# A change to a kernel

A Trainium2 kernel in raw Bass. Each change is traced through the code before it is run; then its result is given, and at the end why.

## The inputs

From the reference program:

~~~python
D_MODEL = 1024
BATCH = 1
SEQ = 256
DEPTH = 4
N_MIXERS = 3
N_MLA_LAYERS = (DEPTH + 2) // 3
N_SWA_LAYERS = (DEPTH + 1) // 3
N_FOX_LAYERS = DEPTH // 3
BLOCK = 128
NEG_INF = -1e30
RMS_EPS = 1e-6
LN_EPS = 1e-5
DEEPNORM_ALPHA = (2 * DEPTH) ** 0.25
DEEPNORM_BETA = (8 * DEPTH) ** -0.25
MLA_HEADS = 16
MLA_NOPE_DIM = 64
MLA_ROPE_DIM = 32
MLA_V_DIM = 64
MLA_Q_RANK = 384
MLA_KV_RANK = 256
ROPE_THETA = 10000.0
MLA_WIDTH = MLA_HEADS * MLA_V_DIM
MLA_IN = MLA_Q_RANK + MLA_KV_RANK + MLA_ROPE_DIM + MLA_WIDTH
SWA_Q_HEADS = 16
SWA_KV_HEADS = 4
SWA_GROUP = SWA_Q_HEADS // SWA_KV_HEADS
SWA_HEAD_DIM = 64
WINDOW = 128
SWA_WIDTH = SWA_Q_HEADS * SWA_HEAD_DIM
SWA_KV_WIDTH = SWA_KV_HEADS * SWA_HEAD_DIM
SWA_IN = 2 * SWA_WIDTH + 2 * SWA_KV_WIDTH
FOX_HEADS = 16
FOX_HEAD_DIM = 64
FOX_WIDTH = FOX_HEADS * FOX_HEAD_DIM
FOX_IN = 4 * FOX_WIDTH + FOX_HEADS
DEPTH_2 = 1
POOL_WINDOWS = (2, 4, 8, 16)
POOL_GROUPS = len(POOL_WINDOWS)
POOL_WIDTH = D_MODEL // 2
EPS = 1e-6
def setup_inputs(seed=0):
    out = dict(first_inputs(seed))
    for name, value in second_inputs(seed + 1).items():
        if name != "x":
            out[name + "_2"] = value
    return out
def setup_inputs(seed=0):
    import zlib
    import numpy as np
    out = dict(_drawn_inputs(seed))
    spreads = {}
    factors = {'mla_q_norm': 8.0,
     'mla_kv_norm': 8.0,
     'swa_sinks': 8.0,
     'b_ada_2': 4.449,
     'norm_mix_g_2': 8.0,
     'pool_scale_2': 3.227,
     'norm_ffn_g_2': 23.878,
     'norm_final_g_2': 7.813}
    for name, (base, spread) in spreads.items():
        noise = np.random.default_rng([zlib.crc32(name.encode()), seed]).standard_normal(out[name].shape)
        drawn = base * np.exp(spread * noise) if base else spread * noise
        out[name] = jnp.asarray(drawn.astype(out[name].dtype))
    for name, factor in factors.items():
        out[name] = (out[name] * factor).astype(out[name].dtype)
    return out
~~~

## The kernel

This version passes the check below. Parts that the changes do not touch are left out, as marked.

~~~python
import concourse.bass as bass
import numpy as np
from concourse import mybir
from contextlib import ExitStack
F32 = mybir.dt.float32
F32R = mybir.dt.float32r
U32 = mybir.dt.uint32
BF16 = mybir.dt.bfloat16
ALU = mybir.AluOpType
ACT = mybir.ActivationFunctionType
AX = mybir.AxisListType
P = 128
S = 256
B = S // P
D = 1024
KD = D // P
DEPTH = 4
ALPHA = float((2 * DEPTH) ** 0.25)
# ... lines 19 to 21 left out
HEADS = 16
HD = 64
Q_RANK, KV_RANK, ROPE = 384, 256, 32
MLA_DK = HD + ROPE
MLA_IN = Q_RANK + KV_RANK + ROPE + D
LATENT = Q_RANK + KV_RANK
MLA_GATE = LATENT + ROPE
# ... lines 29 to 31 left out
MOBA_HEADS = 8
AW = MOBA_HEADS * HD
# ... lines 34 to 37 left out
GT = 4
NKEYS = 128
TOPK = 16
HK = PEER_HEADS * TOPK
COLS = 512
CK = 4
CHUNK = CK * COLS
PIECE = CHUNK // 2
PACE = 15
PK = CK // 2
RAW = 2
# ... lines 49 to 54 stand in the diff
KEPT = [("ident", P), ("iota", NKEYS), ("zeros", P)]
TABLES = KEPT + [("causal", 384), ("dist", 384), ("ones", S),
                 ("mcos", 32), ("msin", 32), ("bcos", 16), ("bsin", 16), ("headrow", HEADS)]
KEPT_W = sum(n for _, n in KEPT)
TABLE_W = sum(n for _, n in TABLES)
# ... lines 60 to 63 left out
def tables():
# ... lines 65 to 73 left out
    parts = {
        "ident": np.eye(P), "causal": np.concatenate([own, zero, own], 1),
        "dist": np.concatenate([i - j - own, i - j + WINDOW - prev, i - j - own], 1),
        "iota": np.broadcast_to(j, (P, P)), "ones": np.ones((P, S)),
# ... lines 78 to 88 left out
def pool_bands():
    out = np.zeros((PG, S, S), np.float32)
    for g, w in enumerate(POOL_WINDOWS):
        for t in range(S):
            lo = max(t + 1 - w, 0)
            out[g, lo:t + 1, t] = np.float32(1.0) / np.float32(min(t + 1, w))
            out[g, t, t] -= 1.0
    return np.ascontiguousarray(out.reshape(PG, B, P, S).transpose(2, 1, 0, 3)).reshape(P, B * PG * S)
class Unit:
    def __init__(self, plan, kind, dst, how, ktiles=KD, cols=COLS, pieces=0, k0=0, col0=0, tiles=4, width=P, pair=None):
        self.kind, self.dst, self.how = kind, dst, how
# ... lines 100 to 102 left out
        self.pair = self.n % PAIRS if pair is None else pair
        same = [u for u in plan if u.pair == self.pair]
        self.before = same[-1] if same else None
        last = plan[-1].count if plan else {"act": 0, "dve": 0}
        self.count = dict(last)
        self.pieces_done = (plan[-1].pieces_done if plan else 0) + pieces
        self.fulls = (plan[-1].fulls if plan else 0) + (pieces == 0)
        self.part_count = []
        for engine, _ in how:
# ... lines 112 to 121 left out
def build(nc, x_in, stream, table_in, bands_in, ln_in, mla_norm_in, sinks_in, wf_in, bf_in, c_in, bada_in, g2_in,
          pool_w_in, pool_scale_in, aug_in, keys_in, x_spill, mod_rows, out):
    n_chunks = stream.shape[0]
    with ExitStack() as ctx:
        def sb(name, shape, dt=F32):
            return ctx.enter_context(nc.sbuf_tensor(name, shape, dt))
        def sem(name):
            return ctx.enter_context(nc.semaphore(name))
# ... lines 130 to 134 left out
        arena = sb("arena", [P, ARENA])
# ... lines 136 to 152 left out
        banks = ctx.enter_context(nc.psum_tensor("banks", [P, 8, COLS], F32))
# ... lines 154 to 174 left out
        mla = dict(h=cut(0, B, MLA_IN), q=cut(3392, B, HEADS * MLA_DK), kv=cut(6464, B, HEADS * 2 * HD),
                   k=cut(10560, B, HEADS * MLA_DK), qT=cut(13632, HEADS, S), kT=cut(17728, HEADS, S),
                   o=cut(10560, B, D), tmp=cut(27200, 4, HEADS, 16), g=cut(28224, LATENT))
        attn = dict(qT=cut(0, KD, S), kT=cut(2048, KD, S), v=cut(4096, B, D), gate=cut(6144, B, D),
# ... lines 179 to 182 left out
        moba = dict(mod=cut(0, 6, D), h=cut(6144, B, D), u=cut(8192, B, AW), q=cut(9216, B, AW), k=cut(10240, B, AW),
# ... lines 184 to 231 left out
        layers = []
        for l in range(DEPTH):
            kind = ("mla", "swa", "fox")[l % 3]
            L = dict(kind=kind, l=l)
            L["xT"] = split_turn_units(KD)
            if kind == "mla":
                L["w_in"] = token_units(mla["h"], MLA_IN)
                L["cT"] = split_turn_units(5)
                L["q_up"] = token_units(mla["q"], HEADS * MLA_DK, ktiles=3, pieces=2)
                L["kv_up"] = [Unit(plan, "token", [heads_of(b, c, c + COLS // P) for b in range(B)], HEADS2, pieces=1, ktiles=2, k0=3)
                              for c in range(0, HEADS, COLS // P)]
                L["kT"] = turn_units(mla["kT"], HEADS, MLA_DK)
                L["qT"] = turn_units(mla["qT"], HEADS, MLA_DK)
                L["late"] = L["qT"][2:]
                L["oT"] = split_turn_units(KD)
            elif kind == "swa":
                L["q"] = feature_units(attn["qT"], KD, [("act", "scaled"), ("dve", "scaled")])
                L["kv"] = [Unit(plan, "mixed", [attn["kT"][:, 0:2], attn["v"][:, :, 0:256]], COPY2, pieces=4)]
                L["gate"] = token_units(attn["gate"], D, SILU2)
                L["late"] = L["gate"]
                L["oT"] = split_turn_units(KD)
            else:
                L["q"] = feature_units(attn["qT"], KD)
                L["f"] = [Unit(plan, "own", [forget[:, 0]], [("dve", "add_bias")])]
                L["k"] = feature_units(attn["kT"], KD)
                L["v"] = token_units(attn["v"], D)
                L["gate"] = token_units(attn["gate"], D, SILU2)
                L["late"] = L["gate"]
                L["oT"] = split_turn_units(KD)
            L["chunks"] = (plan[-1].pieces_done - (layers[-1]["out"][-1].pieces_done if layers else 0)) // 2
# ... lines 262 to 264 left out
            L["ada"] = ada_units()
            layers.append(L)
        M = dict(kind="moba", l=DEPTH)
        M["hT"] = split_turn_units(KD)
        M["u"] = token_units(moba["u"], AW)
        M["q"] = token_units(moba["q"], AW)
        M["k"] = token_units(moba["k"], AW)
        M["v"] = token_units(moba["v"], AW)
        def pool_mix():
            return [Unit(plan, "own", [(0, 2), (2, 4)], [("both", "pool_scale")] * 2)]
        def gate_units(lo, hi):
            return [Unit(plan, "token", [moba["gates"][:, b, c:c + COLS] for b in range(B)], SIGM2, pieces=4) for c in range(lo, hi, COLS)]
        M["gates"] = gate_units(0, 2 * COLS)
        M["qT"] = turn_units(moba["qT"], 4)
        M["kT"] = turn_units(moba["kT"], 4)
        M["diffT"] = [Unit(plan, "own", [moba["diffT"][:, 0:2], moba["diffT"][:, 2:4]], COPY2)]
        M["gates"] += gate_units(2 * COLS, 4 * COLS)
        M["mixT"] = pool_mix()
        M["pool"] = [Unit(plan, "token", [moba["m"][:, b, c * COLS:(c + 1) * COLS] for b in range(B)], [("dve", "gate_pool")] * 2,
                          ktiles=4, pieces=2, col0=c) for c in range(2)]
        M["oT"] = split_turn_units(4, t_at=4)
        M["attn"] = [Unit(plan, "token", [moba["m"][:, b, c * COLS:(c + 1) * COLS] for b in range(B)], [("dve", "gate_attn")] * 2,
# ... lines 287 to 295 left out
        kept_loaded = sem("kept_loaded")
        x_loaded, tables_loaded, ln_loaded, norm_loaded = sem("x_loaded"), sem("tables_loaded"), sem("ln_loaded"), sem("norm_loaded")
        spilled, keys_loaded, end_loaded = sem("spilled"), sem("keys_loaded"), sem("end_loaded")
        piece_hi, piece_lo, hidden_hi, hidden_lo = sem("piece_hi"), sem("piece_lo"), sem("hidden_hi"), sem("hidden_lo")
        fox_loaded, moba_loaded, g2_loaded = sem("fox_loaded"), sem("moba_loaded"), sem("g2_loaded")
        piece_landed = [sem(f"piece_landed{s}") for s in range(RAW * CK // PK)]
        piece_used, unit_full = sem("piece_used"), sem("unit_full")
        evac_act, evac_dve = sem("evac_act"), sem("evac_dve")
        x_ready, x_half, h_half = sem("x_ready"), sem("x_half"), sem("h_half")
        ln_used = sem("ln_used")
        dve_order, act_order = sem("dve_order"), sem("act_order")
        var_ready, dev_ready = sem("var_ready"), sem("dev_ready")
        squares_ready, latent_ready, gate_silu = sem("squares_ready"), sem("latent_ready"), sem("gate_silu")
        q_roped, k_roped, k_built = sem("q_roped"), sem("k_roped"), sem("k_built")
# ... lines 310 to 316 stand in the diff
        bada_loaded, sum_cleared, ada_used = sem("bada_loaded"), sem("sum_cleared"), sem("ada_used")
        ada_summed = sem("ada_summed")
        c_silu, h_ready, merged_ready = sem("c_silu"), sem("h_ready"), sem("merged_ready")
        eps_ready = sem("eps_ready")
        shifted_ready, exp_ready, pick_ready = sem("shifted_ready"), sem("exp_ready"), sem("pick_ready")
        a_taken = sem("a_taken")
        wf_split = sem("wf_split")
        key_matched = sem("key_matched")
        hot_ready, g_full, g_taken = sem("hot_ready"), sem("g_full"), sem("g_taken")
        rms_ready, stored = sem("rms_ready"), sem("stored")
        evac_sem = {"act": evac_act, "dve": evac_dve}
        def wait_full(eng, unit):
            if unit.pieces:
                eng.wait_ge(piece_used, unit.pieces_done)
            else:
                eng.wait_ge(unit_full, unit.fulls)
        def wait_put(eng, units):
            for e in ("act", "dve"):
                counts = [part[e] for u in units for part in u.part_count if e in part]
                if counts:
                    eng.wait_ge(evac_sem[e], max(counts))
# ... lines 338 to 340 left out
        ADA_CHUNKS = ADA_UNITS * KD // CK
        ADA_LANDED = 16 * DEPTH * ADA_CHUNKS // RAW
        n_pieces = 2 * (n_chunks - DEPTH * ADA_CHUNKS)
        FIRST_U = n_pieces - 2 * NKEYS
        FIRST_V = n_pieces - NKEYS
        HALF = NKEYS // 2
        @block.sync
        def _(sp):
# ... lines 349 to 351 left out
            for L in layers:
# ... lines 353 to 372 left out
            with sp.Fori(at // RAW, n_chunks // RAW) as turn:
                for s in range(RAW):
                    for half in range(2):
                        sp.wait_ge(piece_lo, 2 * RAW * turn - 2 * RAW + 2 * s + half + 1 - 2 * DEPTH * ADA_CHUNKS)
# ... lines 377 to 381 left out
            sp.wait_ge(stored, 16 * B)
        @block.gpsimd
        def _(pool):
            def load(dst, src, signal):
                pool.dma_start(dst, src).then_inc(signal, 16)
# ... lines 387 to 392 stand in the diff
                x1, x2 = q[:, :, HD:HD + 16], q[:, :, HD + 16:]
                cos, sin = (const(name)[:, 16 * b:16 * b + 16].unsqueeze(1).broadcast_to([P, HEADS, 16]) for name in ("mcos", "msin"))
                tmp = [mla["tmp"][:, t] for t in range(4)]
                if turned[0]:
                    pool.wait_ge(queries_turned, turned[0])
                pool.tensor_tensor(tmp[0], x1, cos, ALU.mult)
                pool.tensor_tensor(tmp[1], x2, sin, ALU.mult)
                pool.tensor_tensor(tmp[2], x2, cos, ALU.mult)
                pool.tensor_tensor(tmp[3], x1, sin, ALU.mult).then_inc(queries_turned, 1)
# ... lines 402 to 407 left out
            load(mla["g"], rows(mla_norm_in[0]), norm_loaded)
# ... lines 409 to 412 left out
            for l in range(DEPTH):
# ... lines 414 to 420 left out
                if layers[l]["kind"] == "fox":
# ... lines 422 to 429 left out
                    own = const("causal")[:, 0:P].unsqueeze(1).broadcast_to([P, HEADS, P])
                    for part in (0, 2):
                        pool.tensor_tensor(forget_mask[:, :, part], forget_mask[:, :, part], own, ALU.add).then_inc(f_masked, 1)
                if layers[l]["kind"] == "mla":
                    pool.wait_ge(tables_loaded, 16)
                    pool.wait_ge(k_roped, l // 3 + 1)
                    wait_put(pool, layers[l]["q_up"])
# ... lines 437 to 444 stand in the diff
                    load(moba["ps"], pool_scale_in, moba_loaded)
                for i in range(ADA_UNITS):
                    n = ADA_UNITS * l + i
                    wait_put(pool, [layers[l]["ada"][i // 2]])
                    pool.dma_start(mod_rows[:, n * COLS:(n + 1) * COLS], ada_sum[i][0:1]).then_inc(mod_stored, 16)
                if l < DEPTH - 1:
                    pool.wait_ge(ln_used, l + 1)
                    load(ln_gb.rearrange("p a n -> p (a n)"), rows(ln_in[l + 1]), ln_loaded)
                if l == DEPTH - 2:
                    load(mla["g"], rows(mla_norm_in[1]), norm_loaded)
            pool.wait_ge(ln_used, DEPTH)
            load(moba["bands"].rearrange("p a b n -> p (a b n)"), bands_in, moba_loaded)
            pool.wait_ge(mod_stored, 16 * DEPTH * ADA_UNITS)
            load(moba["mod"][:, 3:6].rearrange("p a n -> p (a n)"), rows(mod_rows[0, 3 * D:]), mod_loaded)
# ... lines 459 to 462 left out
            pool.wait_ge(x_ready, DEPTH + 1)
# ... lines 464 to 470 left out
        def _(pe):
            piece = [0]
            def bank_free(unit):
                if unit.before is not None and unit.pair < PAIRS:
# ... lines 475 to 486 left out
            def project(unit, late=()):
# ... lines 488 to 490 left out
                for _ in range(unit.pieces):
# ... lines 492 to 494 left out
                    for kt in range(min(PK, unit.ktiles - k)):
                        first, last = k == 0, k == unit.ktiles - 1
                        a = unit.k0 + k
                        if unit.kind == "token":
# ... lines 499 to 501 left out
                        elif unit.kind == "feature":
# ... lines 503 to 516 left out
            def turn(unit, src):
                bank_free(unit)
                for t in range(unit.tiles):
                    for b in range(B):
                        c = (unit.col0 + t) * unit.width
                        mm = pe.transpose(bank_of(unit, t // 2)[0:unit.width, (t % 2) * S + b * P:(t % 2) * S + (b + 1) * P],
                                          src[:, b, c:c + unit.width], ident)
# ... lines 524 to 544 left out
            def ada_rows(l):
                pe.wait_ge(ada_summed, ADA_UNITS * (l + 1))
                pe.wait_ge(out_taken, heads_done[0])
# ... lines 548 to 575 left out
            def attention(heads, q, k, v, ada=0, late=(), beside=()):
                g0 = heads_done[0]
                def turn_probs(h):
                    g = g0 + h
                    pe.wait_ge(probs_ready, g + 1)
                    if g >= 1:
                        pe.wait_ge(probsT_ready, g)
                    for c in range(3):
                        mm = pe.transpose(banks[:, 6, c * P:(c + 1) * P], probs[:, g % 2, c * P:(c + 1) * P], ident)
                    mm.then_inc(probsT_full, 1)
                def outputs(h):
                    g = g0 + h
                    pe.wait_ge(probsT_ready, g + 1)
                    if g >= 1:
                        pe.wait_ge(out_taken, g)
                    o = banks[:, 7, 0:2 * HD]
                    pt = probsT[:, g % 2]
                    pe.matmul(o[:, 0:HD], pt[:, 0:P], v(h, 0), start=True, stop=True, skip_group_check=True)
                    pe.matmul(o[:, HD:2 * HD], pt[:, P:2 * P], v(h, 0), start=False, stop=False, skip_group_check=True)
                    pe.matmul(o[:, HD:2 * HD], pt[:, 2 * P:3 * P], v(h, 1), start=False, stop=True,
                              skip_group_check=True).then_inc(out_full, 1)
                for i in range(heads + 2):
                    if ada and i == 0:
                        wait_put(pe, late[:1])
                        ada_chunk(0)
                    if beside and i == 2:
                        wait_put(pe, late)
                    if i != 1 and max(i + 1, 2) < heads:
                        scores(max(i + 1, 2), q, k)
                    if ada and i == 5:
                        wait_put(pe, late)
                    if i % 2 == 1 and 2 <= i // 2 <= ada:
                        ada_chunk(i // 2 - 1)
                    if 1 <= i <= heads:
                        turn_probs(i - 1)
                    if i >= 2:
                        outputs(i - 2)
                    if 0 <= i - 2 < 4 * len(beside):
                        project_half(beside[(i - 2) // 4], (i - 2) % 4)
                heads_done[0] += heads
            pe.wait_ge(x_loaded, 16)
            pe.wait_ge(kept_loaded, 16)
            for L in layers:
# ... lines 619 to 624 left out
                if L["kind"] == "mla":
# ... lines 626 to 628 left out
                    for u in L["cT"]:
                        turn(u, mla["h"])
# ... lines 631 to 634 left out
                    for u, ready in zip(L["kT"], L["kv_up"]):
                        wait_put(pe, [ready])
                        turn(u, mla["k"])
                    pe.wait_ge(q_roped, l // 3 + 1)
                    for u in L["qT"][:2]:
                        turn(u, mla["q"])
                    wait_put(pe, L["kT"] + L["qT"][:1])
                    queries, keys = lambda h: mla["qT"][0:MLA_DK, h], lambda h: mla["kT"][0:MLA_DK, h]
                    first_scores(queries, keys)
                    for u in L["qT"][2:]:
                        turn(u, mla["q"])
                    wait_put(pe, L["qT"][1:2])
                    attention(HEADS, queries, keys, lambda h, b: mla["kv"][:, b, 2 * HD * h + HD:2 * HD * (h + 1)],
                              ada=ADA_CHUNKS, late=L["late"])
                    o = mla["o"]
                elif L["kind"] == "swa":
                    for i, u in enumerate(L["q"] + L["kv"] + L["gate"][:1]):
# ... lines 652 to 655 left out
                    queries = lambda h: attn["qT"][half(h):half(h) + HD, h // 8 * 4 + h % 4]
                    keys = lambda h: attn["kT"][half(h):half(h) + HD, h // 8]
                    first_scores(queries, keys)
                    project(L["gate"][1])
                    attention(HEADS, queries, keys,
                              lambda h, b: attn["v"][:, b, HD * (h // SWA_GROUP):HD * (h // SWA_GROUP + 1)],
                              ada=ADA_CHUNKS, late=L["late"])
                    o = attn["o"]
                else:
# ... lines 665 to 673 left out
                    for u in L["k"] + L["v"] + L["gate"][:1]:
                        project(u)
                    wait_put(pe, L["q"] + L["k"] + L["v"])
                    queries = lambda h: attn["qT"][HD * (h % 2):HD * (h % 2 + 1), h // 2]
                    keys = lambda h: attn["kT"][HD * (h % 2):HD * (h % 2 + 1), h // 2]
                    first_scores(queries, keys)
                    project(L["gate"][1])
                    attention(HEADS, queries, keys, lambda h, b: attn["v"][:, b, HD * h:HD * (h + 1)],
                              ada=ADA_CHUNKS, late=L["late"])
# ... lines 683 to 689 stand in the diff
                    project(u, L["oT"][1:] if i == 0 else ())
                ada_rows(l)
            for c, u in enumerate(M["hT"]):
                pe.wait_ge(h_half, c + 1)
                turn(u, moba["h"])
# ... lines 695 to 698 left out
            for u in M["qT"]:
                turn(u, moba["q"])
            pe.wait_ge(k_built, 3)
            for u in M["kT"]:
                turn(u, moba["k"])
# ... lines 704 to 707 left out
            for g in range(PG):
                for b in range(B):
                    mm = pe.matmul(bank_of(unit, g // 2)[:, (g % 2) * S:(g % 2 + 1) * S], moba["u"][:, b, g * P:(g + 1) * P],
                                   moba["bands"][:, b, g], start=(g % 2 == 0 and b == 0), stop=(b == B - 1), skip_group_check=True)
# ... lines 712 to 714 left out
            queries = lambda h: moba["qT"][HD * (h % 2):HD * (h % 2 + 1), h // 2]
            keys = lambda h: moba["kT"][HD * (h % 2):HD * (h % 2 + 1), h // 2]
# ... lines 717 to 721 left out
            for g in range(PG):
                mm = pe.matmul(bank_of(unit, g // 2)[:, (g % 2) * S:(g % 2 + 1) * S], moba["pw"][:, g], moba["diffT"][:, g],
# ... lines 724 to 726 left out
            attention(MOBA_HEADS, queries, keys, lambda h, b: moba["v"][:, b, HD * h:HD * (h + 1)], late=M["mixT"], beside=M["pool"])
            pe.wait_ge(out_taken, heads_done[0])
            for u in M["oT"]:
                turn(u, moba["o"])
            wait_put(pe, M["oT"])
            for u in M["attn"]:
                project(u)
            pe.wait_ge(merged_ready, 1)
            for u in M["mT"]:
                turn(u, moba["m"])
# ... lines 737 to 756 left out
            def first_table(j, s):
# ... lines 758 to 760 left out
                for k in range(KD):
                    mm = parts_product(banks[:, s, 0:S], [x[:, k] for x in w], [xT_hi[:, k], xT_lo[:, k]], k == 0, k == KD - 1)
                mm.then_inc(piece_used, 1)
            def gates(m, s):
                pe.wait_ge(hot_ready, m + s + 1)
                pe.wait_ge(g_taken, m + s + 1)
                for t in range(GT):
                    for part in range(3):
                        mm = pe.matmul(banks[:, 4 + s % 2, t * HALF:(t + 1) * HALF], hot2[:, s % 2, t // 2, :, t % 2], hot1[:, s % 2, part, t // 2, :, t % 2],
# ... lines 770 to 785 left out
            pe.wait_ge(out_taken, heads_done[0])
# ... lines 787 to 806 left out
        def _(act):
# ... lines 808 to 816 left out
            def split_ahead(pieces):
                while done[0] < pieces + RING:
                    if done[0] >= RING:
                        act.wait_ge(piece_used, done[0] - RING + 1)
                    earlier = sum(done[0] >= L["out"][0].pieces_done - L["out"][0].pieces + RING for L in layers)
                    split_piece(done[0] // RING * RING, done[0] % RING, earlier * ADA_LANDED // DEPTH)
                    done[0] += 1
# ... lines 824 to 827 left out
            def evacuate_only(unit):
                for part, (engine, how) in enumerate(unit.how):
# ... lines 830 to 835 left out
                    if how == "keys_values":
                        src = bank_of(unit, part).rearrange("p (h d) -> p h d", d=2 * HD)
                        act.activation(dst[0], src[:, :, 0:HD], ACT.Copy)
                        act.activation(dst[1], src[:, :, HD:], ACT.Copy).then_inc(evac_act, 1)
                        continue
                    if how == "pool_scale":
                        act.wait_ge(moba_loaded, 48)
                        for t in range(2):
                            ins = act.activation(xT_hi[:, dst[0] + t], bank_of(unit, part)[:, t * S:(t + 1) * S], ACT.Copy,
                                                 scale=moba["ps"][:, dst[0] + t:dst[0] + t + 1])
# ... lines 846 to 848 left out
                    src = bank_of(unit, part)[0:dst.shape[0], 0:n]
                    if len(dst.shape) == 3:
                        src = src.rearrange("p (a n) -> p a n", a=dst.shape[1])
                    if how == "scaled":
                        act.activation(dst, src, ACT.Copy, scale=HD ** -0.5).then_inc(evac_act, 1)
                        continue
                    fn = {"copy": ACT.Copy, "split": ACT.Copy, "silu": ACT.Silu, "sigmoid": ACT.Sigmoid}[how]
                    act.activation(dst, src, fn).then_inc(evac_act, 1)
            heads_done = [0]
            def attention(heads, kind, last_gate=None, mix=None, beside=()):
                g0 = heads_done[0]
                before = beside[0].pieces_done - beside[0].pieces if beside else 0
                for i in range(heads + 1):
                    if i < heads:
                        g = g0 + i
                        act.wait_ge(max_ready, g + 1)
                        if g >= 2:
                            act.wait_ge(probsT_full, g - 1)
                        if g >= 4:
                            act.wait_ge(out_taken, g - 3)
                        if kind == "swa":
                            act.activation(sink_exp[:, g % 4], neg_max[:, g % 4], ACT.Exp, bias=sink[:, i:i + 1])
                        for b, (lo, hi) in enumerate(((0, P), (P, 3 * P))):
                            ins = act.activation(probs[:, g % 2, lo:hi], s_sb[:, g % 2, lo:hi], ACT.Exp,
                                                 bias=neg_max[:, g % 4, b:b + 1], accum_out=row_sum[:, g % 4, b:b + 1])
                        ins.then_inc(probs_ready, 1)
                    if i >= 1:
                        g = g0 + i - 1
                        act.wait_ge(probsT_full, g + 1)
                        if g >= 2:
                            act.wait_ge(out_full, g - 1)
                        act.activation(probsT[:, g % 2], banks[:, 6, 0:384], ACT.Copy).then_inc(probsT_ready, 1)
                    if i == 2 and last_gate is not None:
                        split_ahead(last_gate.pieces_done)
                    if i == 0 and mix is not None:
                        evacuate_only(mix)
                        split_ahead(mix.pieces_done)
                    if beside and i >= 4 and i % 2 == 0:
                        split_ahead(before + i // 2 - 1)
                heads_done[0] += heads
            def deviation(n, scale, eps, src):
                act.wait_ge(var_ready, n)
                act.activation(small[:, 0:B], src, ACT.Sqrt, bias=small[:, eps:eps + 1], scale=scale).then_inc(dev_ready, 1)
# ... lines 892 to 895 left out
            for L in layers:
# ... lines 897 to 900 left out
                if L["kind"] == "mla":
# ... lines 902 to 909 left out
                    act.activation(small[:, 14:16], small[:, 10:12], ACT.Sqrt, bias=small[:, 5:6],
                                   scale=1.0 / KV_RANK).then_inc(squares_ready, 1)
# ... lines 912 to 917 left out
                    ins.then_inc(gate_silu, 1)
# ... lines 919 to 952 left out
            def mean_square(x):
# ... lines 954 to 958 left out
                act.activation(small[:, 0:B], small[:, 8:8 + B], ACT.Sqrt, bias=small[:, 5:6], scale=1.0 / D).then_inc(dev_ready, 1)
            act.wait_ge(x_ready, DEPTH)
# ... lines 961 to 971 left out
            act.wait_ge(x_ready, DEPTH + 1)
# ... lines 973 to 1015 left out
            act.wait_ge(x_ready, DEPTH + 2)
            for b in range(B):
                link(act.activation(y_end[:, b], x_end[:, b], ACT.Square, accum_out=small[:, 8 + b:9 + b]))
            act.activation(small[:, 0:B], small[:, 8:8 + B], ACT.Sqrt, bias=small[:, 5:6], scale=1.0 / D).then_inc(dev_ready, 1)
        @block.vector
        def _(dve):
# ... lines 1022 to 1039 left out
            def split_ahead(pieces):
                while done[0] < pieces + RING:
                    split_next()
            def evacuate(unit):
                split_ahead(unit.pieces_done - 1)
                evacuate_only(unit)
                split_ahead(unit.pieces_done)
            def evacuate_only(unit):
                for part, (engine, how) in enumerate(unit.how):
# ... lines 1049 to 1053 left out
                    if engine == "both":
                        dve.wait_ge(evac_act, unit.part_count[part]["act"])
                        lo, hi = dst
                        if how == "split":
                            ins = dve.tensor_tensor(xT_lo[:, lo:hi], bank[:, 0:(hi - lo) * S].rearrange("p (a n) -> p a n", a=hi - lo),
                                                    xT_hi[:, lo:hi].bitcast(F32), ALU.subtract)
                        else:
                            dve.wait_ge(moba_loaded, 48)
                            for t in range(2):
                                ins = dve.scalar_tensor_tensor(out=xT_lo[:, lo + t], in0=bank[:, t * S:(t + 1) * S],
                                                               scalar=moba["ps"][:, lo + t:lo + t + 1],
                                                               in1=xT_hi[:, lo + t].bitcast(F32), op0=ALU.mult, op1=ALU.subtract)
                        ins.then_inc(evac_dve, 1)
                        continue
                    if how == "keys_values":
                        src = bank.rearrange("p (h d) -> p h d", d=2 * HD)
                        dve.tensor_copy(dst[0], src[:, :, 0:HD])
                        dve.tensor_copy(dst[1], src[:, :, HD:]).then_inc(evac_dve, 1)
                        continue
                    n = int(np.prod(dst.shape[1:]))
                    src = bank[0:dst.shape[0], 0:n]
                    if len(dst.shape) == 3:
                        src = src.rearrange("p (a n) -> p a n", a=dst.shape[1])
                    if how == "copy":
                        ins = dve.tensor_copy(dst, src)
                    elif how == "three_parts":
                        link(dve.tensor_copy(picked[:, 2], src[:, 0]))
                        link(dve.tensor_tensor(g_rest, src[:, 0], picked[:, 2], ALU.subtract))
                        link(dve.tensor_copy(picked[:, 3], g_rest))
                        ins = dve.tensor_tensor(picked[:, 4], g_rest, picked[:, 3], ALU.subtract)
                    elif how == "scaled":
                        ins = dve.tensor_scalar(dst, src, HD ** -0.5, None, ALU.mult)
                    elif how == "residual":
                        ins = dve.scalar_tensor_tensor(out=dst, in0=dst, scalar=ALPHA, in1=src, op0=ALU.mult, op1=ALU.add)
                    elif how == "add_bias":
                        ins = dve.tensor_scalar(dst, src, bf[:, 0:1], None, ALU.add)
                    elif how == "gate_pool":
                        c = unit.col0 * COLS
                        ins = dve.tensor_tensor(dst, src, moba["gates"][:, part, c:c + COLS], ALU.mult)
                    elif how == "gate_attn":
                        dve.wait_ge(evac_dve, unit.part_count[part]["dve"] - 1)
                        c = D + unit.col0 * COLS
                        link(dve.tensor_tensor(gated[:, 0], src, moba["gates"][:, part, c:c + COLS], ALU.mult))
                        ins = dve.tensor_tensor(dst, dst, gated[:, 0], ALU.add)
                    elif how == "gate1":
                        dve.wait_ge(evac_dve, unit.part_count[part]["dve"] - 1)
                        link(dve.tensor_tensor(gated[:, 0], src, moba["mod"][:, 2, unit.col0:unit.col0 + COLS], ALU.mult))
# ... lines 1101 to 1103 left out
            gated = s_sb[:, :, :].rearrange("p a n -> p (a n)")[:, 0:COLS].unsqueeze(1)
            def ada_unit(n):
                dve.wait_ge(ada_used, 2 * n + 2)
                dve.wait_ge(bada_loaded, 16 * ADA_UNITS * (n // ADA_UNITS + 1))
                t = ada_sum[n % ADA_UNITS]
# ... lines 1109 to 1115 stand in the diff
                def scale_mask(h):
                    g = g0 + h
                    dve.wait_ge(scores_full, g + 1)
                    if g >= 2:
                        dve.wait_ge(probs_ready, g - 1)
                    raw_scores = banks[:, 4 + g % 2, 0:384]
                    if kind == "swa":
                        slope = float(2.0 ** (-8.0 * (h + 1) / HEADS))
                        ins = dve.scalar_tensor_tensor(out=s_sb[:, g % 2], in0=const("dist"), scalar=-slope, in1=raw_scores,
                                                       op0=ALU.mult, op1=ALU.add)
                    else:
                        added = forget_mask[:, h].rearrange("p c n -> p (c n)") if kind == "fox" else const("causal")
                        ins = dve.scalar_tensor_tensor(out=s_sb[:, g % 2], in0=raw_scores, scalar=scale, in1=added,
                                                       op0=ALU.mult, op1=ALU.add)
# ... lines 1130 to 1133 left out
                    if kind == "swa":
# ... lines 1135 to 1137 left out
                def normalise(h):
                    g = g0 + h
                    dve.wait_ge(probs_ready, g + 1)
                    r = row_sum[:, g % 4]
                    if kind == "swa":
# ... lines 1143 to 1155 stand in the diff
                for h in range(2):
                    scale_mask(h)
                if between is not None:
                    between()
                for i in range(2, heads + 2):
                    if i < heads:
                        scale_mask(i)
                    if i == 2 and gate_ready is not None:
                        gate_ready()
                    if i == 3 and last_split is not None:
                        last_split()
                    if i >= 2:
                        normalise(i - 2)
                    if ada is not None and i % 4 == 0 and 2 <= i // 4 <= ADA_UNITS + 1:
                        ada_unit(ADA_UNITS * ada + i // 4 - 2)
                    if beside and i >= 5 and i % 2 == 1:
                        split_ahead(before + i // 2 - 1)
                        if i == 7:
                            evacuate_only(beside[0])
                heads_done[0] += heads
            def rotate(x1, x2, cos, sin, tmp, last):
                note(dve.tensor_tensor(tmp[0], x1, cos, ALU.mult))
                note(dve.tensor_tensor(tmp[1], x2, sin, ALU.mult))
                note(dve.tensor_tensor(tmp[2], x2, cos, ALU.mult))
                link(dve.tensor_tensor(tmp[3], x1, sin, ALU.mult))
# ... lines 1181 to 1183 left out
                if last is not None:
# ... lines 1185 to 1190 left out
            def layer_norm(l):
                settle()
                for c, u in enumerate(layers[l]["out"]):
                    split_ahead(u.pieces_done - 1)
# ... lines 1195 to 1204 left out
                for c in range(0, D, COLS):
                    for b in range(B):
                        x = x_tok[:, b, c:c + COLS]
                        note(dve.scalar_tensor_tensor(out=x, in0=x, scalar=mean_var[:, b, 0:1], in1=ln_gb[:, 0, c:c + COLS],
                                                      op0=ALU.subtract, op1=ALU.mult))
                    settle()
                    for b in range(B):
                        x = x_tok[:, b, c:c + COLS]
                        note(dve.scalar_tensor_tensor(out=x, in0=x, scalar=small[:, 2 + b:3 + b], in1=ln_gb[:, 1, c:c + COLS],
                                                      op0=ALU.mult, op1=ALU.add))
# ... lines 1215 to 1218 left out
            def modulate(h, gain, scale, shift):
                link(dve.scalar_tensor_tensor(out=scale, in0=scale, scalar=1.0, in1=gain, op0=ALU.add, op1=ALU.mult))
                inverse_root()
                for c in range(0, D, COLS):
                    for b in range(B):
                        note(dve.scalar_tensor_tensor(out=h[:, b, c:c + COLS], in0=x_tok[:, b, c:c + COLS],
                                                      scalar=small[:, 2 + b:3 + b], in1=scale[:, c:c + COLS], op0=ALU.mult, op1=ALU.mult))
# ... lines 1226 to 1230 left out
                dve.sem_inc(h_ready, 1)
            dve.memset(small[:, 4:5], LN_EPS)
            dve.memset(small[:, 5:6], RMS_EPS).then_inc(eps_ready, 1)
            for L in layers:
                l = L["l"]
# ... lines 1236 to 1243 stand in the diff
                    dve.wait_ge(squares_ready, l // 3 + 1)
                    dve.wait_ge(norm_loaded, 16 * (l // 3 + 1))
                    link(dve.reciprocal(small[:, 12:16], small[:, 12:16]))
                    for b in range(B):
                        for a, (lo, hi) in enumerate(((0, Q_RANK), (Q_RANK, LATENT))):
                            note(dve.scalar_tensor_tensor(out=mla["h"][:, b, lo:hi], in0=mla["h"][:, b, lo:hi],
                                                          scalar=small[:, 12 + 2 * a + b:13 + 2 * a + b],
                                                          in1=mla["g"][:, lo:hi], op0=ALU.mult, op1=ALU.mult))
# ... lines 1252 to 1254 left out
                    for b in range(B):
                        kr = mla["h"][:, b, LATENT:MLA_GATE]
                        rotate(kr[:, 0:16], kr[:, 16:32], const("mcos")[:, 16 * b:16 * b + 16], const("msin")[:, 16 * b:16 * b + 16],
                               [mla["tmp"][:, t, 0] for t in range(4)], None)
# ... lines 1259 to 1263 left out
                    if l == 0:
                        dve.wait_ge(fox_loaded, 48)
                        note(dve.tensor_scalar(neg_sink[:, :], sink[:, :], -1.0, None, ALU.mult))
                        link(dve.tensor_copy(wf_hi[:, :, :], wf[:, :, :]))
                        dve.tensor_tensor(wf_lo[:, :, :], wf[:, :, :], wf_hi[:, :, :].bitcast(F32), ALU.subtract).then_inc(wf_split, 1)
                    for u in L["kT"] + L["qT"][:2]:
                        evacuate(u)
# ... lines 1271 to 1283 stand in the diff
                        evacuate(u)
                    wait_put(dve, L["f"])
                    z, t = forget[:, 0], forget[:, 1]
                    link(dve.tensor_scalar(t, z, -1.0, None, ALU.mult))
                    dve.tensor_tensor(t, t, z, ALU.max).then_inc(f_abs, 1)
                    link(dve.tensor_scalar(z, z, 0.0, None, ALU.min))
                    for u in L["k"]:
                        evacuate(u)
                    dve.wait_ge(f_exp, 1)
                    link(dve.tensor_tensor(z, z, forget[:, 2], ALU.subtract))
                    link(dve.tensor_tensor_scan(t, const("ones")[0:HEADS], z, 0.0, ALU.mult, ALU.add))
# ... lines 1295 to 1302 stand in the diff
                layer_norm(l)
            dve.wait_ge(mod_loaded, 16)
            dve.wait_ge(g2_loaded, 16)
            modulate(moba["h"], gain, moba["mod"][:, 1], moba["mod"][:, 0])
            for u in M["hT"]:
# ... lines 1308 to 1310 left out
            for name, signal in (("q", q_roped), ("k", k_built)):
                wait_put(dve, M[name])
                for b in range(B):
                    xh = moba[name][:, b].rearrange("p (h d) -> p h d", d=HD)
                    cos = const("bcos")[:, 8 * b:8 * b + 8].unsqueeze(1).broadcast_to([P, MOBA_HEADS, 8])
                    sin = const("bsin")[:, 8 * b:8 * b + 8].unsqueeze(1).broadcast_to([P, MOBA_HEADS, 8])
                    rotate(xh[:, :, 0:8], xh[:, :, 8:16], cos, sin, [moba["tmp"][:, t] for t in range(4)],
                           signal if b == B - 1 else None)
            for u in M["gates"][:2] + M["qT"] + M["kT"] + M["diffT"] + M["gates"][2:3]:
                evacuate(u)
            def mix():
# ... lines 1322 to 1328 stand in the diff
            for u in M["oT"]:
                evacuate_only(u)
            split_ahead(M["pool"][1].pieces_done)
            wait_put(dve, M["pool"])
            dve.wait_ge(probs_ready, heads_done[0])
            for u in M["attn"]:
                evacuate(u)
            wait_put(dve, M["attn"])
# ... lines 1337 to 1343 left out
            modulate(peer["h"], gain, moba["mod"][:, 4], moba["mod"][:, 3])
# ... lines 1345 to 1356 left out
            for b in range(B):
# ... lines 1358 to 1385 left out
                link(dve.tensor_tensor(square, halves[:, :, 0].unsqueeze(3).broadcast_to(full),
                                       halves[:, :, 1].unsqueeze(2).broadcast_to(full), ALU.add))
                pace(22)
                for lo in (0, 8):
                    for h in range(PEER_HEADS):
                        note(dve.max(cv[:, b, h, lo:lo + 8], cand[:, h]))
                        pace(3)
                    settle()
                    for h in range(PEER_HEADS):
                        note(dve.max_index(ci[:, b, h, lo:lo + 8], cv[:, b, h, lo:lo + 8], cand[:, h]))
                        pace(3)
                    settle()
                    if lo == 0:
# ... lines 1399 to 1403 left out
                dve.tensor_tensor(peer_exp[:, b], cv[:, b], cv[:, b, :, 0:1].broadcast_to(wide), ALU.subtract).then_inc(shifted_ready, 1)
# ... lines 1405 to 1420 left out
            for b in range(B):
# ... lines 1422 to 1425 left out
                dve.tensor_tensor(peer["pick"][:, b, 2].rearrange("p (h k) -> p h k", k=TOPK), peer_exp[:, b],
                                  small[:, 16 + 8 * b:24 + 8 * b].unsqueeze(2).broadcast_to(wide), ALU.mult).then_inc(pick_ready, 1)
# ... lines 1428 to 1432 left out
            def one_hot(half, m, s):
                picks = [picked[:, side, bass.ds(GT * m + GT * s, GT)].rearrange("p (g t) -> p g t", t=2).unsqueeze(2)
                         for side in range(5)]
                mine, every = [P, GT // 2, HALF, 2], [P, GT // 2, NKEYS, 2]
                if half or s:
                    dve.wait_ge(hot_ready, half * HALF + m + s)
                dve.tensor_tensor(match1, keys_rep[:, half * HALF:(half + 1) * HALF].unsqueeze(1).broadcast_to(mine),
                                  picks[0].broadcast_to(mine), ALU.is_equal).then_inc(key_matched, 1)
# ... lines 1441 to 1445 left out
            def gate_hidden(half, m, s):
                dve.wait_ge(g_full, half * HALF + m + s + 1)
                mine = hidden[:, half * HALF:(half + 1) * HALF, bass.ds(GT * m + GT * s, GT)]
                dve.tensor_tensor(mine, mine, banks[:, 4 + s % 2, 0:GT * HALF].rearrange("p (t n) -> p n t", t=GT),
                                  ALU.mult).then_inc(g_taken, 1)
# ... lines 1451 to 1492 left out
            for b in range(B):
                dve.scalar_tensor_tensor(out=y_end[:, b], in0=x_end[:, b], scalar=small[:, 2 + b:3 + b], in1=final_gain,
                                         op0=ALU.mult, op1=ALU.mult).then_inc(rms_ready, 1)
def lay_out(a):
# ... lines 1497 to 1519 left out
    heads = [8 * (i // 4) + 4 * f + i % 4 for i in range(8) for f in range(2)]
# ... lines 1521 to 1569 left out
~~~

## The check

Each version is built for the chip and then run in the instruction-level simulator with its race detector on. The run must end, and the outputs must be finite and agree with the reference within bounds. A version can fail by a data race, a semaphore race, a deadlock, NaN or inf, wrong values, a read of memory that it has not written, or a refusal by the build. The simulator fills memory that was never written with NaN and refuses most reads of bytes that still belong to an earlier tile. The race detector takes semaphore waits and drains, with what follows from them, as order. Queue order serves between TensorE's matmuls and transposes, except in the row-tile case below; on another engine it does not order a compute instruction's write after an earlier compute instruction's read, whatever the distance. It also counts as data races, when nothing orders them, two engines on one PSUM bank and 32-partition quadrant, reads included; two matmuls from different row tiles of one tiling mode into one bank and quadrant; and two Pool instructions in which different Q7 cores both read or both write the same 16 partitions, the cores being counted from each operand's start partition. A wait on an engine's compute instruction covers its earlier compute instructions. Most reads of SBUF or PSUM bytes last written under another tensor's name are refused, padding included.

## Change 1, to the kernel above

~~~diff
--- before.py
+++ after.py
@@ -49,6 +49,7 @@
 RING = 4
 PAIRS = 2
 ADA_UNITS = 6 * D // COLS // DEPTH
+GATE_GROUPS = ((0, 4), (4, 8), (8, 12), (12, 15), (15, 16))
 ARENA = NKEYS * S
 X_TOK = 22528
 REST = X_TOK + B * D
@@ -310,7 +311,7 @@
         queries_turned = sem("queries_turned")
         scores_full, scores_taken, max_ready = sem("scores_full"), sem("scores_taken"), sem("max_ready")
         probs_ready, probsT_full, probsT_ready = sem("probs_ready"), sem("probsT_full"), sem("probsT_ready")
-        out_full, out_taken = sem("out_full"), sem("out_taken")
+        out_full, out_taken, gated_heads = sem("out_full"), sem("out_taken"), sem("gated_heads")
         f_abs, f_exp, f_ready = sem("f_abs"), sem("f_exp"), sem("f_ready")
         f_stored, f_spread, f_masked = sem("f_stored"), sem("f_spread"), sem("f_masked")
         c_loaded, mod_stored, mod_loaded = sem("c_loaded"), sem("mod_stored"), sem("mod_loaded")
@@ -387,6 +388,19 @@
             def rows(src):
                 return src.partition_broadcast(P)
             load(kept[:, :], table_in[:, 0:KEPT_W], kept_loaded)
+            def gate_heads(l):
+                L = layers[l]
+                if L["kind"] == "mla":
+                    pool.wait_ge(gate_silu, l // 3 + 1)
+                    o, gate = mla["o"], mla["h"][:, :, MLA_GATE:]
+                else:
+                    wait_put(pool, L["gate"])
+                    o, gate = attn["o"], attn["gate"]
+                for lo, hi in GATE_GROUPS:
+                    pool.wait_ge(out_taken, HEADS * l + hi)
+                    mine = o[:, :, lo * HD:hi * HD]
+                    pool.tensor_tensor(mine, mine, gate[:, :, lo * HD:hi * HD], ALU.mult).then_inc(gated_heads, 1)
+                pool.wait_ge(gated_heads, len(GATE_GROUPS) * (l + 1))
             turned = [0]
             def rotate_queries(b):
                 q = mla["q"][:, b].rearrange("p (h d) -> p h d", d=MLA_DK)
@@ -437,8 +451,8 @@
                     for b in range(B):
                         rotate_queries(b)
                     pool.sem_inc(q_roped, 1)
+                gate_heads(l)
                 if l == DEPTH - 1:
-                    pool.wait_ge(out_taken, DEPTH * HEADS)
                     load(moba["mod"][:, 0:3].rearrange("p a n -> p (a n)"), rows(mod_rows[0, 0:3 * D]), mod_loaded)
                     load(gain, rows(g2_in[0]), g2_loaded)
                     load(moba["pw"], pool_w_in, moba_loaded)
@@ -683,7 +697,8 @@
                     o = attn["o"]
                 pe.wait_ge(out_taken, heads_done[0])
                 pe.wait_ge(ada_summed, ADA_UNITS * (l + 1))
-                for u in L["oT"]:
+                for u, groups in zip(L["oT"], (2, len(GATE_GROUPS))):
+                    pe.wait_ge(gated_heads, len(GATE_GROUPS) * l + groups)
                     turn(u, o)
                 wait_put(pe, L["oT"][0:1])
                 for i, u in enumerate(L["out"]):
@@ -1109,7 +1124,7 @@
                 bank = layers[n // ADA_UNITS]["ada_banks"][n % ADA_UNITS]
                 dve.scalar_tensor_tensor(out=t, in0=banks[:, bank], scalar=1.0 / 32, in1=t, op0=ALU.mult,
                                          op1=ALU.add).then_inc(ada_summed, 1)
-            def attention(heads, kind, scale, o, gate, ada=None, between=None, gate_ready=None, last_split=None,
+            def attention(heads, kind, scale, o, ada=None, between=None, gate_ready=None, last_split=None,
                           beside=()):
                 g0 = heads_done[0]
                 before = beside[0].pieces_done - beside[0].pieces if beside else 0
@@ -1143,13 +1158,8 @@
                         link(dve.tensor_tensor(r, r, sink_exp[:, g % 4], ALU.add))
                     link(dve.reciprocal(r, r))
                     dve.wait_ge(out_full, g + 1)
-                    for b in range(B):
-                        src = banks[:, 7, b * HD:(b + 1) * HD]
-                        if gate is None:
-                            ins = dve.tensor_scalar(o[:, b, h * HD:(h + 1) * HD], src, r[:, b:b + 1], None, ALU.mult)
-                        else:
-                            ins = dve.scalar_tensor_tensor(out=o[:, b, h * HD:(h + 1) * HD], in0=src, scalar=r[:, b:b + 1],
-                                                           in1=gate[:, b, h * HD:(h + 1) * HD], op0=ALU.mult, op1=ALU.mult)
+                    ins = dve.tensor_tensor(o[:, :, h * HD:(h + 1) * HD], banks[:, 7, 0:B * HD].rearrange("p (b d) -> p b d", b=B),
+                                            r.unsqueeze(2).broadcast_to([P, B, HD]), ALU.mult)
                     ins.then_inc(out_taken, 1)
                 if kind == "fox":
                     dve.wait_ge(f_masked, 2)
@@ -1236,8 +1246,6 @@
                 for u in L["xT"]:
                     evacuate_only(u)
                 split_ahead(L["xT"][-1].pieces_done)
-                def gates_landed():
-                    wait_put(dve, L["gate"])
                 if L["kind"] == "mla":
                     for u in L["w_in"][0:2]:
                         evacuate(u)
@@ -1271,13 +1279,12 @@
                     def queries_left():
                         for u in L["qT"][2:]:
                             evacuate(u)
-                    attention(HEADS, "mla", float(MLA_DK ** -0.5), mla["o"], mla["h"][:, :, MLA_GATE:], l, queries_left,
-                              lambda: dve.wait_ge(gate_silu, l // 3 + 1))
+                    attention(HEADS, "mla", float(MLA_DK ** -0.5), mla["o"], l, queries_left)
                 elif L["kind"] == "swa":
                     for u in L["q"] + L["kv"] + L["gate"][:1]:
                         evacuate(u)
-                    attention(HEADS, "swa", HD ** -0.5, attn["o"], attn["gate"], l,
-                              lambda: split_ahead(L["gate"][1].pieces_done - 1), gates_landed,
+                    attention(HEADS, "swa", HD ** -0.5, attn["o"], l,
+                              lambda: split_ahead(L["gate"][1].pieces_done - 1), None,
                               lambda: split_ahead(L["gate"][1].pieces_done))
                 else:
                     for u in L["q"] + L["f"]:
@@ -1295,8 +1302,8 @@
                     dve.tensor_scalar(z, t, -1.0, None, ALU.mult).then_inc(f_ready, 1)
                     for u in L["v"] + L["gate"][:1]:
                         evacuate(u)
-                    attention(HEADS, "fox", HD ** -0.5, attn["o"], attn["gate"], l,
-                              lambda: split_ahead(L["gate"][1].pieces_done - 1), gates_landed,
+                    attention(HEADS, "fox", HD ** -0.5, attn["o"], l,
+                              lambda: split_ahead(L["gate"][1].pieces_done - 1), None,
                               lambda: split_ahead(L["gate"][1].pieces_done))
                 for u in L["oT"]:
                     evacuate(u)
@@ -1322,7 +1329,7 @@
                 split_ahead(M["gates"][3].pieces_done - 1)
                 evacuate_only(M["mixT"][0])
                 split_ahead(M["mixT"][0].pieces_done)
-            attention(MOBA_HEADS, "moba", HD ** -0.5, moba["o"], None, between=mix,
+            attention(MOBA_HEADS, "moba", HD ** -0.5, moba["o"], between=mix,
                       gate_ready=lambda: wait_put(dve, M["gates"]), beside=M["pool"])
             split_ahead(M["pool"][1].pieces_done - 1)
             evacuate_only(M["pool"][1])
~~~

### Trace

1. Hunks in order.
   - `GATE_GROUPS` is new: five head ranges covering 0 to 16.
   - `gated_heads` is a new semaphore.
   - `gate_heads(l)` on Pool multiplies `o` by `gate` in place.
   - It is called after the rotation or mask work; the `out_taken` wait at the last layer goes.
   - PE waits `gated_heads` before each `oT` turn.
   - DVE `attention` loses its `gate` parameter.
   - `normalise` becomes one `tensor_tensor` from bank 7.
   - `gates_landed` and the `gate_silu` wait leave DVE, and the four calls change.

2. Call binding. The signature is now `heads, kind, scale, o, ada, between, gate_ready, last_split, beside`. The mla call gives `l` and `queries_left`. The swa and fox calls give `l`, a lambda, `None`, a lambda, so `last_split` still runs at i = 3. The moba call uses keywords and has `ada=None`. At l = 0, `ada is not None` still holds. Nothing shifts.

3. The new DVE operand. The output is `o[:, :, h*HD:(h+1)*HD]`, [128, 2, 64]. The input `banks[:, 7, 0:128]` is rearranged to [128, 2, 64], which matches PE's two column ranges `o[:, 0:HD]` and `o[:, HD:2 * HD]`. `r` is `row_sum[:, g % 4]`, [128, 2], broadcast over d, so block b meets sum b, as `r[:, b:b+1]` did. Only one input is in PSUM, and it is read as fp32; the output is SBUF. The Trainium skill's page "VectorE: DVE Perf Modes" warns that a same-engine read after write is stale without a semaphore; `link(dve.reciprocal(r, r))` still stands in front, though the helper's body is left out.

4. Can slot g % 4 be overwritten early? For g = 4, ACT waits `out_taken >= 1`, incremented by the last instruction that reads slot 0. For g = 63 it waits 60, and head 59 used slot 3. Bank 7: PE's `outputs` for g waits `out_taken >= g`. One instruction now carries both halves and the increment, so both uses are covered.

5. Pool's counts, with HEADS = 16. At l = 0 the waits on `out_taken` are 4, 8, 12, 15, 16. At l = 2 they are 36, 40, 44, 47, 48. At l = 3 they are 52, 56, 60, 63, 64. Head h of layer l raises the count to 16l + h + 1, so a wait for 16l + hi covers heads lo to hi - 1. `gated_heads` ends at 5, 10, 15, 20, and Pool is its only writer.

6. Does PE's 2 match the first turn? `turn` uses four tiles of width 128, columns 0 to 511, which are heads 0 to 7 and groups (0,4) and (4,8). `split_turn_units` is left out, but `h_half` with `c + 1` on `M["hT"]` and two banks of two 256-wide tiles per unit point to two units for KD = 8. The second unit waits 5l + 5, columns 512 to 1023, all groups. At l = 3 the values are 17 and 20. A third unit would be dropped by `zip`, but eight tiles fill exactly two four-tile units.

7. Is the gate complete when Pool reads it? For swa and fox, `wait_put(pool, L["gate"])` takes the largest ACT evacuation count of both gate units. For mla, `gate_silu >= l // 3 + 1` gives 1 and 2; the increment sits on `ins`, ACT's last silu of that block, whose start is left out, and the old DVE read relied on the same count for all 1024 columns. `MLA_GATE` is 672 and `MLA_IN` 1696, so the slice has 1024 columns. Column h*64 pairs with head h as the removed code paired it, including swa, where `normalise(h)` used the same h for both.

8. Pool operands. Each is fp32 in SBUF, starts at partition 0 and has shape [128, 2, n], with n = 256, 192 or 64. No PSUM operand appears. Different cores never meet on 16 partitions, because all start partitions are equal. The in-place output has the same pattern as its first input. DVE writes later head columns while Pool works on earlier ones; for example DVE writes column 256 onward while Pool holds 0 to 255, so no bytes are shared.

9. Could Pool's reads of the gate be overwritten? The last-layer load puts `moba["mod"][:, 0:3]` at arena 0 to 3071, over `mla["h"]` at 0 to 3391, which holds the gate. The removed wait for `out_taken` 64 once covered the DVE reads. Now `gate_heads(3)` waits for 64 before its last group and then ends with `pool.wait_ge(gated_heads, 20)`, so Pool's own reads have finished before the DMA is issued. The loads behind it are covered too, and DVE's part is covered by `out_taken`.

10. Pool's later writes need the same check, since queue order does not order a write after a read. Layer 3's `rotate_queries` writes `q` at 3392 to 6463, over `attn["gate"]` from 6144, which Pool read in layers 1 and 2. The closing `gated_heads` waits for 10 and 15 order that. Evacuations of the next layer into `h`, `kv` or `qT` follow PE's products, which follow PE's wait on all five groups.

11. DVE's lost waits. Did anything else lean on `gates_landed`? DVE next takes `oT` from banks, under its own `wait_full` and evacuation waits in `evacuate`. Its first writes on gate memory come in the next layer, after PE has seen 5l + 5; Pool reached that only after the gate count. In mla, ACT's silu stands earlier in ACT's stream than the exponentials, whose `probs_ready` DVE waits for. `mla["o"]` at 10560 lies over `mla["k"]`, but `out_full` follows PE's turns of `k`. The moba call keeps its `gate_ready`.

12. Is there a cycle? Pool in `gate_heads(l)` needs ACT's gate and DVE's 16 heads. Those heads need PE scores, probabilities, `f_masked` for fox and `q_roped` for mla, the last two incremented by Pool ahead of this call. The `bada_loaded` loads used by `ada_unit` in the same attention lie in left-out lines; the printed Pool work after the call includes ada stores, which wait on evacuations after `ada_rows`, and the LN load, which waits for `ln_used >= l + 1`. Neither is needed by attention l. PE reaches the new waits only after `out_taken` 16(l + 1), when Pool's remaining groups can all run. At l = 3 `mod_loaded` is first needed after the last layer norm. The chain moves forward only.

13. Numerics: the product is still score output times reciprocal times gate in fp32, with at most a rounding difference. PE reads `o` only after both factors are in.

14. Weighing: no fault was met. The riskiest new access is Pool's read of the mla gate, which the last layer's `moba["mod"]` load overwrites; `pool.wait_ge(gated_heads, len(GATE_GROUPS) * (l + 1))` closes it. The residual doubt is in left-out bodies such as `split_turn_units` and Pool's first lines of the loop. The forecast is that the version passes.

Verdict before the run: it passes the check (chance of passing: 88 in 100).

### Result

The version passed the check. It also gave the right result on a Trainium2 chip.

## Why change 1 passed

A near version failed with a data race:

~~~text
RaceCondition: Single-core race (core 0)
WRITE(arena) without proper synchronization with prior op READ(arena) which is Pool instruction #95, but this WRITE is only synchronized with Pool instructions through #94. The current op is SDMA packets on SWDGE queue 0 (qPoolDynamic) engines 0,1,2,3,4,5,6,7,8,9,10,11,12,13,14,15 (#36 on engine 0).
Prior Instruction I-636 :  PL TensorTensor wait:S[out_taken]>=52 out=[dt.float32@arena_set+10560:[[32768, 128], [1024, 2], [1, 256]]] in=[dt.float32@arena_set+10560:[[32768, 128], [1024, 2], [1, 256]], dt.float32@arena_set+672:[[32768, 128], [1696, 2], [1, 256]]] op=AluOpType.mult  update:S[gated_heads]++1
[cut]
~~~

From that version to this one:

~~~diff
--- before.py
+++ after.py
@@ -401,4 +401,5 @@
                     mine = o[:, :, lo * HD:hi * HD]
                     pool.tensor_tensor(mine, mine, gate[:, :, lo * HD:hi * HD], ALU.mult).then_inc(gated_heads, 1)
+                pool.wait_ge(gated_heads, len(GATE_GROUPS) * (l + 1))
             turned = [0]
             def rotate_queries(b):
~~~

The weakest place is Pool's read of the mla gate in layer 3. `gate_heads` reads `mla["h"][:, :, MLA_GATE:]`, and directly after the call Pool issues `load(moba["mod"][:, 0:3]...)`, which writes arena columns 0 to 3071. `mla["h"]` covers 0 to 3391, so the two overlap. The wait for `out_taken` at 64 inside the last group covers DVE's instructions; it says nothing of Pool's own products in this layer.

The closing `pool.wait_ge(gated_heads, len(GATE_GROUPS) * (l + 1))` asks for 20 and so covers all five.

The near version lacks only that line. Its message names Pool #95, waiting `out_taken` >= 52 (48 + 4, the first group of layer 3), reading at 672 with row step 1696. Those reads are columns 672 to 927 and 2368 to 2623, inside the DMA's range, and the DMA was ordered only through #94. The message names the write's tensor, `arena`, but not the columns written; the `mod` load is the first DMA that Pool issues after these products, and its range holds the columns read.

The deciding rule comes from the message and the check: issue order on the Pool queue does not order a later DMA's write after an earlier compute instruction's read. The Trainium skill's page "GPSIMD Engine Reference" agrees that completion gates only what waits on the instruction's semaphore. In the kernel before the change DVE read the gate, and `pool.wait_ge(out_taken, DEPTH * HEADS)` protected the load.

The trace in hindsight. The forecast was right. Step 9 decided it: it found the load over `mla["h"]`, saw that the removed wait had covered DVE reads, and closed Pool's own reads with the count of 20. The near version's message shows that same pair unordered once the line is gone. Step 6 inferred two `oT` units from left-out `split_turn_units`, step 7 relied on a `gate_silu` block whose start is left out, and step 3 on the unseen body of `link`. The clean pass and the chip's right result settle these doubts for this kernel.

To carry over. When reads of a buffer move to the engine that later issues a DMA over that buffer, check that a wait covers that engine's own last reads; the wait that covered the former reader does not, and queue order does not stand in for it.
